# Reordering of the ScalarE mixer step and of VectorE's waits around the shared z / C·B PSUM bank

A Trainium2 kernel in raw Bass, reviewed for correctness before it was run.

## The reference

~~~python
import jax, jax.numpy as jnp
from jax import lax
import numpy as np
D_MODEL = 1024
BATCH = 1
SEQ = 2048
DEPTH = 1
N_META = 16
EXPAND = 2
D_MIX = EXPAND * D_MODEL
POOL_WINDOWS = (2, 4, 8, 16)
N_POOL_GROUPS = len(POOL_WINDOWS)
D_POOL = D_MIX // 4
POOL_GROUP = D_POOL // N_POOL_GROUPS
MAX_WINDOW = max(POOL_WINDOWS)
D_SSM = D_MIX - D_POOL
SSM_HEAD_DIM = 64
N_SSM_HEADS = D_SSM // SSM_HEAD_DIM
N_SSM_GROUPS = 4
HEADS_PER_GROUP = N_SSM_HEADS // N_SSM_GROUPS
D_STATE = 128
CONV_WIDTH = 4
CHUNK = 128
D_XBC = D_SSM + 2 * N_SSM_GROUPS * D_STATE
D_IN_PROJ = D_POOL + D_SSM + D_XBC + N_SSM_HEADS
META_PAD = (-N_META) % CHUNK
D_FF = 4 * D_MODEL
EPS = 1e-5
kernel_name = "hymba_pool_ssd_hybrid"
def rms_norm(x, w):
    x32 = x.astype(jnp.float32)
    y = x32 * lax.rsqrt(jnp.mean(x32 * x32, axis=-1, keepdims=True) + EPS)
    return (y * w.astype(jnp.float32)).astype(x.dtype)
def pool_mixer(u, pool_w, pool_scale):
    bsz, L, _ = u.shape
    ug = u.astype(jnp.float32).reshape(bsz, L, N_POOL_GROUPS, POOL_GROUP)
    csum = jnp.cumsum(ug, axis=1)
    cp = jnp.pad(csum, ((0, 0), (MAX_WINDOW, 0), (0, 0), (0, 0)))
    pos = jnp.arange(L)
    pooled = []
    for gi, w in enumerate(POOL_WINDOWS):
        win_sum = cp[:, MAX_WINDOW:, gi] - cp[:, MAX_WINDOW - w:MAX_WINDOW - w + L, gi]
        count = jnp.minimum(pos + 1, w).astype(jnp.float32)[None, :, None]
        pooled.append(win_sum / count - ug[:, :, gi])
    pooled = jnp.stack(pooled, axis=2)
    mixed = jnp.einsum('blgc,gcd->blgd', pooled, pool_w.astype(jnp.float32))
    out = mixed.reshape(bsz, L, D_POOL) * pool_scale.astype(jnp.float32)
    return out.astype(u.dtype)
def causal_dwconv(x, w, b):
    y = lax.conv_general_dilated(
        x, w[:, None, :].astype(x.dtype), window_strides=(1,),
        padding=[(CONV_WIDTH - 1, 0)], dimension_numbers=('NWC', 'WIO', 'NWC'),
        feature_group_count=x.shape[-1])
    return y + b.astype(x.dtype)
def ssd_chunked(xs, dt, a, bs, cs):
    bsz, T = xs.shape[:2]
    nc = T // CHUNK
    G, R, P, N = N_SSM_GROUPS, HEADS_PER_GROUP, SSM_HEAD_DIM, D_STATE
    x = xs.reshape(bsz, nc, CHUNK, G, R, P)
    d = dt.reshape(bsz, nc, CHUNK, G, R)
    bc = bs.reshape(bsz, nc, CHUNK, G, N)
    cc = cs.reshape(bsz, nc, CHUNK, G, N)
    a_cs = jnp.cumsum(d * a, axis=2)
    xdt = x * d[..., None]
    causal = jnp.tril(jnp.ones((CHUNK, CHUNK), dtype=bool))
    seg = a_cs[:, :, :, None] - a_cs[:, :, None, :]
    decay = jnp.exp(jnp.where(causal[None, None, :, :, None, None], seg, -jnp.inf))
    cb = jnp.einsum('bclgn,bcsgn->bclsg', cc, bc)
    y_diag = jnp.einsum('bclsgr,bcsgrp->bclgrp', cb[..., None] * decay, xdt)
    decay_to_end = jnp.exp(a_cs[:, :, -1:] - a_cs)
    states = jnp.einsum('bclgn,bclgr,bclgrp->bcgrpn', bc, decay_to_end, xdt)
    chunk_decay = jnp.exp(a_cs[:, :, -1])
    def step(carry, inp):
        st, dec = inp
        return carry * dec[..., None, None] + st, carry
    init = jnp.zeros((bsz, G, R, P, N), dtype=xs.dtype)
    _, prev = lax.scan(step, init, (jnp.moveaxis(states, 1, 0), jnp.moveaxis(chunk_decay, 1, 0)))
    prev = jnp.moveaxis(prev, 0, 1)
    y_off = jnp.einsum('bclgn,bcgrpn,bclgr->bclgrp', cc, prev, jnp.exp(a_cs))
    return (y_diag + y_off).reshape(bsz, T, G, R, P)
def ssd_mixer(z, xbc, dt_raw, conv_w, conv_b, dt_bias, a_log, d_skip, ssm_norm_w):
    bsz, L, _ = z.shape
    G, R, P, N = N_SSM_GROUPS, HEADS_PER_GROUP, SSM_HEAD_DIM, D_STATE
    T = L + META_PAD
    xbc_p = jnp.pad(xbc, ((0, 0), (META_PAD, 0), (0, 0)))
    dt_p = jnp.pad(dt_raw, ((0, 0), (META_PAD, 0), (0, 0)))
    xbc_c = jax.nn.silu(causal_dwconv(xbc_p, conv_w, conv_b)).astype(jnp.float32)
    valid = (jnp.arange(T) >= META_PAD)[None, :, None]
    dt = jnp.where(valid, jax.nn.softplus(dt_p.astype(jnp.float32) + dt_bias.astype(jnp.float32)), 0.0)
    xs = xbc_c[..., :D_SSM].reshape(bsz, T, G, R, P)
    bs = xbc_c[..., D_SSM:D_SSM + G * N].reshape(bsz, T, G, N)
    cs = xbc_c[..., D_SSM + G * N:].reshape(bsz, T, G, N)
    a = -jnp.exp(a_log.astype(jnp.float32)).reshape(G, R)
    y = ssd_chunked(xs, dt.reshape(bsz, T, G, R), a, bs, cs)
    y = y + d_skip.astype(jnp.float32).reshape(G, R)[..., None] * xs
    y = y[:, META_PAD:].reshape(bsz, L, G, R * P)
    y = y * jax.nn.silu(z.astype(jnp.float32).reshape(bsz, L, G, R * P))
    y = y * lax.rsqrt(jnp.mean(y * y, axis=-1, keepdims=True) + EPS)
    y = y * ssm_norm_w.astype(jnp.float32).reshape(G, R * P)
    return y.reshape(bsz, L, D_SSM).astype(z.dtype)
def setup_inputs(seed: int = 0) -> dict:
    key = jax.random.key(seed)
    ks = jax.random.split(key, 20)
    f32 = jnp.float32
    nrm = lambda k, shape, s: jax.random.normal(k, shape, f32) * s
    dt0 = jnp.exp(jax.random.uniform(ks[8], (DEPTH, N_SSM_HEADS), f32, np.log(1e-3), np.log(1e-1)))
    return {
        "x": nrm(ks[0], (BATCH, SEQ, D_MODEL), 1.0),
        "meta": nrm(ks[1], (N_META, D_MODEL), 1.0),
        "norm_mix_w": 1.0 + nrm(ks[2], (DEPTH, D_MODEL), 0.05),
        "w_in": nrm(ks[3], (DEPTH, D_MODEL, D_IN_PROJ), D_MODEL ** -0.5),
        "pool_w": nrm(ks[4], (DEPTH, N_POOL_GROUPS, POOL_GROUP, POOL_GROUP), POOL_GROUP ** -0.5),
        "pool_scale": 1.0 + nrm(ks[5], (DEPTH, D_POOL), 0.1),
        "conv_w": nrm(ks[6], (DEPTH, CONV_WIDTH, D_XBC), CONV_WIDTH ** -0.5),
        "conv_b": nrm(ks[7], (DEPTH, D_XBC), 0.02),
        "dt_bias": dt0 + jnp.log(-jnp.expm1(-dt0)),
        "a_log": jnp.log(jax.random.uniform(ks[9], (DEPTH, N_SSM_HEADS), f32, 1.0, 16.0)),
        "d_skip": 1.0 + nrm(ks[10], (DEPTH, N_SSM_HEADS), 0.1),
        "ssm_norm_w": 1.0 + nrm(ks[11], (DEPTH, D_SSM), 0.05),
        "w_out": nrm(ks[12], (DEPTH, D_MIX, D_MODEL), D_MIX ** -0.5),
        "norm_ffn_w": 1.0 + nrm(ks[13], (DEPTH, D_MODEL), 0.05),
        "w_ff1": nrm(ks[14], (DEPTH, D_MODEL, D_FF), D_MODEL ** -0.5),
        "w_ff2": nrm(ks[15], (DEPTH, D_FF, D_MODEL), D_FF ** -0.5),
        "norm_f_w": 1.0 + nrm(ks[16], (D_MODEL,), 0.05),
    }
def reference(x, meta, norm_mix_w, w_in, pool_w, pool_scale, conv_w, conv_b, dt_bias, a_log,
              d_skip, ssm_norm_w, w_out, norm_ffn_w, w_ff1, w_ff2, norm_f_w):
    bsz = x.shape[0]
    h = jnp.concatenate(
        [jnp.broadcast_to(meta[None].astype(x.dtype), (bsz, N_META, D_MODEL)), x], axis=1)
    for i in range(DEPTH):
        hn = rms_norm(h, norm_mix_w[i])
        proj = jnp.einsum('bld,de->ble', hn, w_in[i])
        u = proj[..., :D_POOL]
        z = proj[..., D_POOL:D_POOL + D_SSM]
        xbc = proj[..., D_POOL + D_SSM:D_POOL + D_SSM + D_XBC]
        dt_raw = proj[..., D_POOL + D_SSM + D_XBC:]
        y_pool = pool_mixer(u, pool_w[i], pool_scale[i])
        y_ssm = ssd_mixer(z, xbc, dt_raw, conv_w[i], conv_b[i], dt_bias[i], a_log[i],
                          d_skip[i], ssm_norm_w[i])
        y = jnp.concatenate([y_pool, y_ssm], axis=-1)
        h = h + jnp.einsum('ble,ed->bld', y, w_out[i])
        hn = rms_norm(h, norm_ffn_w[i])
        ff = jnp.square(jax.nn.relu(jnp.einsum('bld,df->blf', hn, w_ff1[i])))
        h = h + jnp.einsum('blf,fd->bld', ff, w_ff2[i])
    out = rms_norm(h, norm_f_w)
    return out[:, N_META:]
_drawn_inputs = setup_inputs
def setup_inputs(seed=0):
    import zlib
    import numpy as np
    out = dict(_drawn_inputs(seed))
    spreads = {}
    factors = {'meta': 2.752, 'conv_b': 2.846}
    for name, (base, spread) in spreads.items():
        noise = np.random.default_rng([zlib.crc32(name.encode()), seed]).standard_normal(out[name].shape)
        drawn = base * np.exp(spread * noise) if base else spread * noise
        out[name] = __import__('jax').numpy.asarray(drawn.astype(out[name].dtype))
    for name, factor in factors.items():
        out[name] = (out[name] * factor).astype(out[name].dtype)
    return out
~~~

## The kernel before

This version failed with a data race:

~~~text
PsumBankConflict: PSUM bank conflict (core 0): Activation READ(bank3) and the earlier DVE READ(bank3) both use PSUM bank 3, partitions 0-31, and nothing orders them: the earlier instruction is DVE instruction #129 and engine Activation is only synchronized with DVE instructions through #128. Two engines may not access one 2048-byte PSUM bank within the same 32-partition quadrant at the same time, reads included and whether or not their bytes overlap (here partitions 0-127 on DVE and 0-127 on Activation): the bank is one single-ported RAM per partition and the hardware does not arbitrate. On trn2 the NEFF runs to completion and NRT reports TRAINIUM_NC_ERROR_TYPE_PSUM_COLLISION (NRT_EXEC_COMPLETED_WITH_ERR, code 1004), a colliding read can return corrupted data and a colliding Activation or DVE write is mostly dropped; measured for every pairing of a PE write, an Activation read or write and a DVE read or write in one block, clean across quadrants and across banks. Order the two with a semaphore wait, or put them on different banks. (neuron-cc's scheduler fences such pairs, in a pass concourse does not run; Tile serializes the accesses to each PSUM bank.)
Prior Instruction I-7538 : DVE TensorTensor wait:S[exp_ready]>=R[DVE_tmp_7534] out=[dt.float32@E_49_set:[[768, 128], [1, 768]]] in=[dt.float32@E_49_set:[[768, 128], [1, 768]], dt.float32@bank3_set+384:[[512, 128], [0, 6], [1, 128]]] op=AluOpType.mult  update:S[g_ready]++1
[cut]
~~~

Parts that the change does not touch are left out, as marked.

~~~python
from contextlib import ExitStack
import concourse.bass as bass
from concourse import mybir
P = 128
D_MODEL, SEQ, N_META = 1024, 2048, 16
D_POOL, D_SSM, HEAD = 512, 1536, 64
GROUPS, HEADS_PER_GROUP = 4, 6
HEADS = GROUPS * HEADS_PER_GROUP
GW = HEADS_PER_GROUP * HEAD
D_FF = 4096
EPS = 1e-5
FAR = -1e30
COL_Z, COL_X = D_POOL, D_POOL + D_SSM
COL_B = COL_X + D_SSM
COL_C = COL_B + GROUPS * P
COL_DT = COL_C + GROUPS * P
TB = 512
BLOCKS = SEQ // TB
CH = TB // P
KT = D_MODEL // P
CONV_TILES = (D_SSM + 2 * GROUPS * P) // P
STEPS = GROUPS * CH
UNITS_G = 8
U_POOL = GROUPS * UNITS_G
U_OUT = U_POOL + D_POOL // P
U_FF = U_OUT + 16
UNITS = U_FF + 64
RING = 4
QUADS = UNITS // RING
UPS = U_OUT + 32
OUT_ORDER = (2, 3, 4, 5, 0, 1, 6, 7)
H_TILES_AFTER = (1, 2, 3, 4)
NEXT_TILES = ((0, 1), (2,), (3,), (4,), (5,), (6,), (7,), ())
F32 = mybir.dt.float32
F32R = mybir.dt.float32r
ALU = mybir.AluOpType
ACT = mybir.ActivationFunctionType
F_PAR = 5 * TB + 16
F_Z = 2 * F_PAR - 16
F_SIZE = F_Z + 3 * TB
F_NORM_W, F_JUNK = CH * D_MODEL, CH * D_MODEL + 1024
POOL_STEPS = 2 + STEPS + STEPS
DVE_STEPS = 94
# ... lines 44 to 68 left out
def build(nc, x, meta, norm_mix_w, w_in, pool_w, pool_scale, conv_w, conv_b, dt_bias, a_log,
          d_skip, ssm_norm_w, w_out, norm_ffn_w, w_ff1, w_ff2, norm_f_w, out):
    ctx = ExitStack()
    with ctx:
        def sb(name, shape, dt=F32):
            return ctx.enter_context(nc.sbuf_tensor(name, shape, dt))
        def sem(name):
            return ctx.enter_context(nc.semaphore(name))
# ... lines 77 to 89 left out
        F = sb("F", [P, F_SIZE])
# ... lines 91 to 93 left out
        E = nc.alloc_sbuf_tensor_at("E", [P, HEADS_PER_GROUP, P], F32, offset=T_lo_at)
# ... lines 95 to 101 left out
        S = sb("S", [P, GROUPS, GW])
# ... lines 103 to 119 left out
        NB = CH * HEADS
# ... lines 121 to 134 left out
        bank = [ctx.enter_context(nc.psum_tensor(f"bank{i}", [P, 512], F32)) for i in range(4)]
        decay_ps = ctx.enter_context(nc.psum_tensor("bank45", [P, 2, 512], F32))
        bank += [decay_ps[:, 0, :], decay_ps[:, 1, :]]
        bank += [ctx.enter_context(nc.psum_tensor(f"bank{i}", [P, 512], F32)) for i in (6, 7)]
        W_CONV, W_BIAS, W_NMIX, W_NFFN, W_PSC, W_NSSM = 0, 80, 100, 108, 116, 120
# ... lines 140 to 183 left out
        ab_ps = sig("ab_ps", STEPS)
        zc_ps = sig("zc_ps", STEPS)
        xb_ready = sig("xb_ready", STEPS)
        exp_ready = sig("exp_ready", STEPS)
        zs_ready = sig("zs_ready", STEPS)
        xw_ready = sig("xw_ready", STEPS)
        g_ready = sig("g_ready", STEPS)
# ... lines 191 to 229 left out
        TILES = 16
# ... lines 231 to 250 left out
        def softplus_rest(steps, rows, n, chunks):
            R, N = slice(0, rows), slice(0, n)
# ... lines 253 to 560 left out
        def mixer_plan():
            for g in range(1, GROUPS + 1):
                for c in range(CH):
                    n = g * UNITS_G + 2 * c
                    n1, n2 = (n, n + 1) if g < GROUPS else (None, U_POOL + c)
                    yield (g - 1) * CH + c, g - 1, c, n1, n2
        with nc.Block() as block:
            @block.sync
# ... lines 569 to 611 left out
            def _(pool):
# ... lines 613 to 618 left out
                with pool.Fori(0, BLOCKS) as b:
                    steps.base, steps.n = b * POOL_STEPS, 0
                    quads = b * QUADS
                    for n in range(UNITS_G):
                        low_part(pool, quads, n + 2)
                    for q, g, c, n1, n2 in mixer_plan():
                        if n1 is not None:
                            low_part(pool, quads, n1 + 2)
                        if q:
                            inverse_root(b, rsy[:, :], ssy[:, :], ssy_ready, q, rsy_ready, 1)
# ... lines 629 to 659 left out
            def _(act):
                def evac(b, n):
# ... lines 662 to 672 left out
                        hist_read.wait(act, b, sum(conv_tile(m) is not None for m in range(n + 1)))
                        nc.scalar.activation(hist[:, ct, :], ps[:, TB - 3:TB], ACT.Copy)
                        nc.scalar.activation(pre[:, s, 3:3 + TB], ps, ACT.Copy
                                             ).then_inc(up_evac.sem, 1)
                    elif n < U_POOL:
                        nc.scalar.activation(pre[:, s, 0:TB], ps, ACT.Tanh, scale=0.5)
                        nc.scalar.activation(acc[:, s, 0:TB], ps, ACT.Copy, scale=0.5
                                             ).then_inc(up_evac.sem, 1)
                    else:
                        nc.scalar.activation(pre[:, s, 16:16 + TB], ps, ACT.Copy
                                             ).then_inc(up_evac.sem, 1)
                def tanh(b, n):
                    if n is None or conv_tile(n) is None:
                        return
                    k = sum(conv_tile(m) is not None for m in range(n + 1))
                    tap_ready.wait(act, b, k)
                    nc.scalar.activation(pre[:, n % 2, 0:TB], acc[:, n % 2, 0:TB], ACT.Tanh
                                         ).then_inc(th_ready.sem, 1)
                def norm_tile(b, i, weight):
                    k = i % KT
                    hn_ps.wait(act, b, i + 1)
                    nc.scalar.activation(hnT_hi[:, k, :], bank[2 + k % 2][:, :], ACT.Copy,
                                         scale=par[:, weight + k:weight + k + 1]
                                         ).then_inc(hn_hi.sem, 1)
                def y_high(b, q):
                    g, c = divmod(q, CH)
                    yT_ps.wait(act, b, q + 1)
                    for i in range(3):
                        w = par[:, W_NSSM + 3 * g + i:W_NSSM + 3 * g + i + 1]
                        last = nc.scalar.activation(T_hi[:, 4 + 3 * g + i, c * P:(c + 1) * P],
                                                    bank[2][:, i * P:(i + 1) * P], ACT.Copy,
                                                    scale=w)
                    last.then_inc(yT_hi.sem, 1)
                def y_norm(b, q):
                    rsy_ready.wait(act, b, q + 1)
                    nc.scalar.activation(y[:, :], y[:, :], ACT.Copy, scale=rsy
                                         ).then_inc(yn_ready.sem, 1)
                def y_squares(b, q):
                    gated.wait(act, b, q + 1)
                    rsy_ready.wait(act, b, q)
                    yn_ready.wait(act, b, q)
                    nc.scalar.activation(yo[:, :], y[:, :], ACT.Square, scale=GW ** -0.5,
                                         accum_out=ssy[:, :]
                                         ).then_inc(ssy_ready.sem, 1)
                def negated_sums(b, g):
                    nc.scalar.activation(seg_s[0:56, g % 2, :],
                                         ones[0:56, :].unsqueeze(1).to_broadcast([56, CH, P]),
                                         ACT.Copy, scale=in_group[:, g:g + 1])
                    acsT_lo_ready.wait(act, b, 1)
                    nc.scalar.activation(seg_s[64:120, g % 2, :], acsT[:, :].bitcast(F32), ACT.Copy,
                                         scale=not_group[:, g:g + 1]
                                         ).then_inc(seg_s_ready.sem, 1)
                def sums(b, src, dst, i):
                    sumsq.wait(act, b, i)
                    nc.scalar.activation(squares[:, 0:src.shape[1]], src, ACT.Square,
                                         scale=D_MODEL ** -0.5, accum_out=dst
                                         ).then_inc(sumsq.sem, 1)
                with act.Fori(0, BLOCKS) as b:
                    quads = b * QUADS
                    dtT_ps.wait(act, b, 1)
                    nc.scalar.activation(win_tmp[0:HEADS, 0:TB], bank[2][0:HEADS, :], ACT.Copy
                                         ).then_inc(dtT_ready.sem, 1)
                    for n in range(UNITS_G):
                        high_part(act, quads, n + 2)
                        evac(b, n)
                        tanh(b, n - 1 if n else None)
                        if n == 1:
                            nv_ready.wait(act, b, 1)
                            nc.scalar.activation(ev[:, :], nv[:, :], ACT.Exp
                                                 ).then_inc(ev_ready.sem, 1)
                        if n == 7:
                            acs_ready.wait(act, b, 1)
                            nc.scalar.activation(ea[:, :], acs[:, :], ACT.Exp)
                            nc.scalar.activation(cd[:, :], alast[:, :], ACT.Exp)
                            nc.scalar.activation(dte[:, :], dte[:, :], ACT.Exp
                                                 ).then_inc(gains_ready.sem, 1)
                    pending = None
                    for q, g, c, n1, n2 in mixer_plan():
                        if q == 0:
                            acsT_ps.wait(act, b, 1)
                            nc.scalar.activation(acsT[0:HEADS, :], bank[3][0:HEADS, :], ACT.Copy
                                                 ).then_inc(acsT_hi_ready.sem, 1)
                            negated_sums(b, 0)
                        if n1 is not None:
                            high_part(act, quads, n1 + 2)
                            evac(b, n1)
                            tanh(b, pending)
                        ab_ps.wait(act, b, q + 1)
                        ydiag_ps.wait(act, b, q)
                        nc.scalar.activation(
                            E[:, :, :].rearrange("p (j r) l -> p j (r l)", j=2),
                            decay_ps[:, :, 0:GW], ACT.Exp).then_inc(exp_ready.sem, 1)
                        if c == 0 and g + 1 < GROUPS:
                            negated_sums(b, g + 1)
                        xb_ps.wait(act, b, q + 1)
                        state_ps.wait(act, b, q)
                        ty_ready.wait(act, b, q)
                        xw_ready.wait(act, b, q)
                        nc.scalar.activation(xb[:, :], bank[2][:, :], ACT.Copy
                                             ).then_inc(xb_ready.sem, 1)
                        if q:
                            y_squares(b, q - 1)
                        tanh(b, n1)
                        zc_ps.wait(act, b, q + 1)
                        gated.wait(act, b, q)
                        nc.scalar.activation(zs[:, :], bank[3][:, 0:GW], ACT.Copy
                                             ).then_inc(zs_ready.sem, 1)
                        high_part(act, quads, n2 + 2)
                        if q:
                            y_norm(b, q - 1)
                        evac(b, n2)
                        if q:
                            y_high(b, q - 1)
                        pending = n2
                    y_squares(b, STEPS - 1)
                    for d in range(2):
                        for u in range(8):
                            high_part(act, quads, U_OUT + d * 8 + u + 2)
                            if d == 0 and u == 0:
                                y_norm(b, STEPS - 1)
                            if d == 0 and u < 2:
                                for i in (2 * u, 2 * u + 1):
                                    mix_ps.wait(act, b, i + 1)
                                    nc.scalar.activation(T_hi[:, i, :], bank[2 + i % 2][:, :],
                                                         ACT.Copy,
                                                         scale=par[:, W_PSC + i:W_PSC + i + 1]
                                                         ).then_inc(mix_hi.sem, 1)
                            if d == 0 and u == 2:
                                y_high(b, STEPS - 1)
                            if d == 1 and u in H_TILES_AFTER:
                                norm_tile(b, H_TILES_AFTER.index(u), W_NFFN)
                            if d == 1 and u >= CH:
                                t = u - CH
                                if t == 0:
                                    down_add.wait(act, b, 4)
                                sums(b, h[:, t, 0:512], ss2[:, 0, t:t + 1], t)
                    for k in range(4, KT):
                        norm_tile(b, k, W_NFFN)
                    down_add.wait(act, b, 8)
                    for t in range(CH):
                        sums(b, h[:, t, 512:1024], ss2[:, 1, t:t + 1], CH + t)
                    for hf in range(2):
                        with act.Fori(0, 4) as i:
                            for r in range(RING):
                                n = U_FF + r
                                qi = quads + hf * 8 + i
                                high_part(act, qi, n + 2)
                                k = b * UPS + i * RING + (hf * 16 + U_OUT + r)
                                act.wait_ge(up_out.sem, k + 1)
                                act.wait_ge(unit_done.sem, RING * qi + (n + 1))
                                nc.scalar.activation(pre[:, r % 2, 0:TB], bank[r % 2][:, :],
                                                     ACT.Relu).then_inc(up_evac.sem, 1)
                                act.wait_ge(up_evac.sem, k + 3)
                                nc.scalar.activation(
                                    T_hi[:, bass.ds(i * RING + r, 1), :].rearrange(
                                        "p a t -> p (a t)"),
                                    pre[:, r % 2, 0:TB], ACT.Square).then_inc(ff_hi.sem, 1)
                        for d in range(2):
                            for kp in range(8):
                                high_part(act, quads, U_FF + hf * 32 + 16 + d * 8 + kp + 2)
                                if hf == 0:
                                    continue
                                if d == 0 and kp < CH:
                                    if kp == 0:
                                        next_loaded.wait(act, b, 16)
                                    sums(b, xn[:, kp, :], ss[:, kp:kp + 1], 2 * CH + kp)
                                if d == 0 and kp >= CH:
                                    rstd_ready.wait(act, b, 1)
                                    t = kp - CH
                                    nc.scalar.activation(xn[:, t, :], xn[:, t, :], ACT.Copy,
                                                         scale=rstd[:, t:t + 1]
                                                         ).then_inc(xn_ready.sem, 1)
                                if d == 1:
                                    for k in NEXT_TILES[kp]:
                                        norm_tile(b, KT + k, W_NMIX)
                    for t in range(CH):
                        down_add.wait(act, b, 21 + t)
                        sums(b, h[:, t, :], ssf[:, t:t + 1], 3 * CH + t)
            @block.tensor
            def _(pe):
                def up_unit(s, k0=0, k1=KT):
                    k3 = "p (k c) -> p k c"
                    whi = w_hi[:, s, :].rearrange(k3, c=P)
                    wlo = w_lo[:, s, :].rearrange(k3, c=P)
                    for k in range(k0, k1):
                        for j, (w, t) in enumerate(((whi, hnT_hi), (whi, hnT_lo), (wlo, hnT_hi))):
                            mm = nc.tensor.matmul(bank[s][:, :], w[:, k, :], t[:, k, :],
                                                  start=(k == 0 and j == 0),
                                                  stop=(k == KT - 1 and j == 2))
                    if k1 == KT:
                        mm.then_inc(unit_done.sem, 1)
                def unit(b, n, k0=0, k1=KT):
                    w_lo_ready.wait(pe, b, n + 1)
                    up_evac.wait(pe, b, n - 1)
                    up_unit(n % 2, k0, k1)
                def down_unit(b, u, kp, bank_free):
                    s = u % 2
                    k3 = "p (k c) -> p k c"
                    whi = w_hi[:, s, :].rearrange(k3, c=512)
                    wlo = w_lo[:, s, :].rearrange(k3, c=512)
                    for t in range(CH):
                        if u == 0:
                            bank_free(t)
                        for kk in range(2):
                            tok = slice(t * P, (t + 1) * P)
                            hi, lo = T_hi[:, 2 * kp + kk, tok], T_lo[:, 2 * kp + kk, tok]
                            for j, (a, w) in enumerate(((hi, whi), (hi, wlo), (lo, whi))):
                                mm = nc.tensor.matmul(bank[4 + t][:, :], a, w[:, kk, :],
# ... lines 881 to 892 left out
                def slot1(b, q, g, c):
# ... lines 894 to 898 left out
                    if c == 0:
                        seg_s_ready.wait(pe, b, g + 1)
                    exp_ready.wait(pe, b, q)
                    for j in range(2):
                        nc.tensor.matmul(
# ... lines 904 to 921 left out
                    g_ready.wait(pe, b, q)
                    zs_ready.wait(pe, b, q)
                    if c == 0:
                        up_out.wait(pe, b, (g + 1) * UNITS_G)
# ... lines 926 to 928 left out
                    nc.tensor.matmul(bank[3][:, GW:GW + P], group_tile(g, 0)[:, cols],
                                     group_tile(g, 1)[:, cols], start=True, stop=True
                                     ).then_inc(zc_ps.sem, 1)
                def y_offset(b, q, g, c):
                    state_ready.wait(pe, b, q)
# ... lines 934 to 953 left out
                with pe.Fori(0, BLOCKS) as b:
# ... lines 955 to 963 left out
                    for n in range(UNITS_G):
# ... lines 965 to 981 left out
                        if n == 7:
# ... lines 983 to 987 left out
                            mm.then_inc(acsT_ps.sem, 1)
                    for q, g, c, n1, n2 in mixer_plan():
                        if n1 is not None:
                            unit(b, n1)
                        if q:
                            slot3(b, q - 1)
# ... lines 994 to 999 left out
                    def after_mixer(t):
                        if t == 0:
                            exp_ready.wait(pe, b, STEPS)
                        elif t == 2:
                            gated.wait(pe, b, STEPS)
# ... lines 1005 to 1079 left out
            def _(dve):
# ... lines 1081 to 1095 left out
                def finish(b, n):
# ... lines 1097 to 1116 left out
                    steps.link(nc.vector.tensor_copy(phist[:, i, :], pre[:, s, TB:TB + 16]))
                    E_ = TB + 16
                    res = F[:, i * TB:(i + 1) * TB]
                    cur, first = pre[:, s, :], 0
                    bufs = [acc[:, s, :], win_tmp[:, :], acc[:, s, :]]
                    for lev in range(i + 1):
                        sh = 1 << lev
                        lo = first + sh
                        if lev == i:
                            steps.link(nc.vector.tensor_tensor(res, cur[:, 16:E_],
                                                               cur[:, 16 - sh:E_ - sh], ALU.add))
                        else:
                            dst = bufs[lev]
                            steps.link(nc.vector.tensor_tensor(dst[:, lo:E_], cur[:, lo:E_],
                                                               cur[:, first:E_ - sh], ALU.add))
                            cur, first = dst, lo
                    nc.vector.scalar_tensor_tensor(res, res, 1.0 / (2 << i), pre[:, s, 16:E_],
                                                   ALU.mult, ALU.subtract
                                                   ).then_inc(up_out.sem, 1)
                def norm_low(b, i, weight):
                    k = i % KT
                    hn_hi.wait(dve, b, i + 1)
                    nc.vector.scalar_tensor_tensor(
                        hnT_lo[:, k, :], bank[2 + k % 2][:, :],
                        par[:, weight + k:weight + k + 1], hnT_hi[:, k, :].bitcast(F32),
                        ALU.mult, ALU.subtract).then_inc(hn_lo.sem, 1)
                def y_finish(b, q):
                    g = q // CH
                    ydiag_ps.wait(dve, b, q + 1)
                    ty_ready.wait(dve, b, q + 1)
                    yT_ps.wait(dve, b, q)
                    ssy_ready.wait(dve, b, q)
                    zs_ready.wait(dve, b, q + 1)
                    steps.link(nc.vector.tensor_tensor(y[:, :], bank[6][:, 0:GW], ty[:, :],
                                                       ALU.add))
                    nc.vector.tensor_tensor(y[:, :], y[:, :], zs[:, :], ALU.mult
                                            ).then_inc(gated.sem, 1)
                    state_ps.wait(dve, b, q + 1)
                    scd_ready.wait(dve, b, q + 1)
                    nc.vector.tensor_tensor(S[:, g, :], bank[7][:, 0:GW], S[:, g, :], ALU.add
                                            ).then_inc(state_ready.sem, 1)
                def y_low(b, q):
                    g, c = divmod(q, CH)
                    yT_hi.wait(dve, b, q + 1)
                    for i in range(3):
                        w = par[:, W_NSSM + 3 * g + i:W_NSSM + 3 * g + i + 1]
                        cols = slice(c * P, (c + 1) * P)
                        last = nc.vector.scalar_tensor_tensor(
                            T_lo[:, 4 + 3 * g + i, cols], bank[2][:, i * P:(i + 1) * P], w,
                            T_hi[:, 4 + 3 * g + i, cols].bitcast(F32), ALU.mult, ALU.subtract)
                    last.then_inc(yT_lo.sem, 1)
                with dve.Fori(0, BLOCKS) as b:
                    steps.base, steps.n = b * DVE_STEPS, 0
                    for n in range(UNITS_G):
                        taps(b, n)
                        if n == 0:
                            dt_raw.wait(dve, b, 1)
                            steps.link(nc.vector.tensor_tensor(
                                v[:, :].rearrange("p (c h) -> p c h", h=HEADS),
                                bank[3][:, 0:NB].rearrange("p (c h) -> p c h", h=HEADS),
                                dtb[:, :].unsqueeze(1).to_broadcast([P, CH, HEADS]), ALU.add))
                            nc.vector.scalar_tensor_tensor(nv[:, :], v[:, :], -1.0, v[:, :],
                                                           ALU.mult, ALU.min
                                                           ).then_inc(nv_ready.sem, 1)
                        if n == 3:
                            ev_ready.wait(dve, b, 1)
                            softplus_rest(steps, P, NB, CH).then_inc(dA_ready.sem, 1)
                        if n == 7:
                            cs_ready.wait(dve, b, 1)
                            steps.link(nc.vector.tensor_copy(acs[:, :], bank[2][:, 128:128 + NB]))
                            steps.link(nc.vector.tensor_copy(alast[:, :],
                                                             bank[2][:, 256:256 + NB]))
                            nc.vector.tensor_tensor(dte[:, :], alast[:, :], acs[:, :],
                                                    ALU.subtract).then_inc(acs_ready.sem, 1)
                        if n:
                            finish(b, n - 1)
                    pending = UNITS_G - 1
                    for q, g, c, n1, n2 in mixer_plan():
                        if c == 0:
                            finish(b, pending)
                        if q == 0:
                            acsT_hi_ready.wait(dve, b, 1)
                            nc.vector.tensor_tensor(acsT[32:32 + HEADS, :], bank[3][0:HEADS, :],
                                                    acsT[0:HEADS, :].bitcast(F32), ALU.subtract
                                                    ).then_inc(acsT_lo_ready.sem, 1)
                            acsT_lo_ready.wait(dve, b, 1)
                            for k in range(CH):
                                nc.vector.tensor_tensor(
                                    seg_l[0:56, k, :, :],
                                    acsT[:, k * P:(k + 1) * P].bitcast(F32).unsqueeze(1
                                        ).to_broadcast([56, HEADS_PER_GROUP, P]),
                                    head_of[:, 0:HEADS_PER_GROUP].unsqueeze(2).to_broadcast(
                                        [56, HEADS_PER_GROUP, P]), ALU.mult
                                    ).then_inc(seg_l_ready.sem, 1)
                            gains_ready.wait(dve, b, 1)
                            steps.link(nc.vector.tensor_tensor(dtw[:, :], dtt[:, :], dte[:, :],
                                                               ALU.mult))
                        taps(b, n1)
                        if q:
                            y_finish(b, q - 1)
                        zc_ps.wait(dve, b, q + 1)
                        exp_ready.wait(dve, b, q + 1)
                        nc.vector.tensor_tensor(
                            E[:, :, :], E[:, :, :],
                            bank[3][:, GW:GW + P].unsqueeze(1).to_broadcast(
                                [P, HEADS_PER_GROUP, P]), ALU.mult).then_inc(g_ready.sem, 1)
                        xb_ready.wait(dve, b, q + 1)
                        nc.vector.tensor_tensor(by_head(xdt[:, :]), by_head(xb[:, 0:GW]),
                                                per_head(dtt, c, g), ALU.mult)
                        nc.vector.tensor_tensor(by_head(xw[:, :]), by_head(xb[:, 0:GW]),
                                                per_head(dtw, c, g), ALU.mult
                                                ).then_inc(xw_ready.sem, 1)
                        if c:
                            finish(b, pending)
                        finish(b, n1)
                        yoff_ps.wait(dve, b, q + 1)
                        ty_ready.wait(dve, b, q)
                        nc.vector.tensor_tensor(by_head(yo[:, :]), by_head(bank[7][:, 0:GW]),
                                                per_head(ea, c, g), ALU.mult
                                                ).then_inc(yo_ready.sem, 1)
                        taps(b, n2)
                        if q:
                            y_low(b, q - 1)
                        pending = n2
                    y_finish(b, STEPS - 1)
                    finish(b, pending)
                    for i in range(4):
                        mix_hi.wait(dve, b, i + 1)
                        nc.vector.scalar_tensor_tensor(
                            T_lo[:, i, :], bank[2 + i % 2][:, :],
                            par[:, W_PSC + i:W_PSC + i + 1], T_hi[:, i, :].bitcast(F32),
                            ALU.mult, ALU.subtract).then_inc(mix_lo.sem, 1)
                    y_low(b, STEPS - 1)
                    def down_sum(b, d, first, of_ffn):
                        n_ps = first // 4 * 3
                        for t in range(CH):
                            if t < CH - 1:
                                down_ps.wait(dve, b, n_ps + t + 1)
                            else:
                                unit_done.wait(dve, b, U_OUT + 8 + 2 * first
                                               + 16 * (first // 8))
                            hs = h[:, t, d * 512:(d + 1) * 512]
                            if of_ffn:
                                ins = nc.vector.scalar_tensor_tensor(
                                    hs, bank[4 + t][:, :], r2[:, t:t + 1], hs, ALU.mult, ALU.add)
                            else:
                                ins = nc.vector.tensor_tensor(hs, bank[4 + t][:, :], hs, ALU.add)
                            ins.then_inc(down_add.sem, 1)
                    h_loaded.wait(dve, b, 16)
                    down_sum(b, 0, 0, False)
                    for k in range(4):
                        norm_low(b, k, W_NFFN)
                    down_sum(b, 1, 4, False)
                    for k in range(4, KT):
                        norm_low(b, k, W_NFFN)
                    sumsq.wait(dve, b, 2 * CH)
                    steps.link(nc.vector.scalar_tensor_tensor(r2[:, :], ss2[:, 0, :], EPS,
                                                              ss2[:, 1, :], ALU.add, ALU.add))
                    nc.vector.reciprocal(r2[:, :], r2[:, :]).then_inc(r2_ready.sem, 1)
                    for hf in range(2):
                        with dve.Fori(0, 4) as i:
                            for r in range(RING):
                                k = b * UPS + i * RING + (hf * 16 + U_OUT + r)
                                m = b * 32 + i * RING + (hf * 16 + r + 1)
                                s = r % 2
                                dve.wait_ge(up_evac.sem, k + 3)
                                nc.vector.tensor_tensor(acc[:, s, 0:TB], pre[:, s, 0:TB],
                                                        pre[:, s, 0:TB], ALU.mult
                                                        ).then_inc(ff_sq.sem, 1)
                                dve.wait_ge(ff_sq.sem, m)
                                dve.wait_ge(ff_hi.sem, m)
                                slot = (slice(None), bass.ds(i * RING + r, 1), slice(None))
                                nc.vector.tensor_tensor(
                                    T_lo[slot].rearrange("p a t -> p (a t)"), acc[:, s, 0:TB],
                                    T_hi[slot].rearrange("p a t -> p (a t)").bitcast(F32),
                                    ALU.subtract).then_inc(up_out.sem, 1)
                        for d in range(2):
                            down_add.wait(dve, b, 8 + hf * 8 + d * 4)
                            r2_ready.wait(dve, b, 1)
                            if hf == 1 and d == 1:
                                for k in range(KT):
                                    norm_low(b, KT + k, W_NMIX)
                            down_sum(b, d, 8 + hf * 8 + d * 4, True)
                    rstd_ready.wait(dve, b, 2)
                    wf_loaded.wait(dve, b, 16)
                    down_add.wait(dve, b, 24)
                    for t in range(CH):
                        nc.vector.scalar_tensor_tensor(
                            h[:, t, :], h[:, t, :], rstd[:, t:t + 1],
                            F[:, F_NORM_W:F_NORM_W + D_MODEL], ALU.mult, ALU.mult
                            ).then_inc(out_ready.sem, 1)
                    assert steps.n == DVE_STEPS, steps.n
_INS = ['x', 'meta', 'norm_mix_w', 'w_in', 'pool_w', 'pool_scale', 'conv_w', 'conv_b', 'dt_bias',
        'a_log', 'd_skip', 'ssm_norm_w', 'w_out', 'norm_ffn_w', 'w_ff1', 'w_ff2', 'norm_f_w']
def kernel(**inputs):
    import numpy as np
    import concourse.bacc as bacc
    from concourse.bass_utils import run_bass_kernel_spmd
    nc = bacc.Bacc("TRN2", target_bir_lowering=False, num_devices=1,
                   dynamic_dma_scratch_size=1024)
    arrays, args = {}, []
    for name in _INS:
        a = np.ascontiguousarray(inputs[name])
        arrays[f"in_{name}"] = a
        args.append(nc.dram_tensor(f"in_{name}", a.shape, mybir.dt.from_np(a.dtype),
                                   kind="ExternalInput").ap())
    args.append(nc.dram_tensor("out", (1, SEQ, D_MODEL), F32, kind="ExternalOutput").ap())
# ... lines 1324 to 1327 left out
~~~

## The change

Each mixer step puts the transposed gate z and the C·B product side by side in bank 3. ScalarE copies the gate out to `zs`, and VectorE multiplies the decay matrix `E` by the product straight from PSUM. The change makes the two readers take turns: ScalarE copies `zs` as soon as `xb` is out, and VectorE starts its multiply after `zs_ready`. The squares and the tanh move behind the copy so that VectorE waits as little as possible.

~~~diff
--- before.py
+++ after.py
@@ -769,15 +769,15 @@
                         ty_ready.wait(act, b, q)
                         xw_ready.wait(act, b, q)
                         nc.scalar.activation(xb[:, :], bank[2][:, :], ACT.Copy
                                              ).then_inc(xb_ready.sem, 1)
-                        if q:
-                            y_squares(b, q - 1)
-                        tanh(b, n1)
                         zc_ps.wait(act, b, q + 1)
                         gated.wait(act, b, q)
                         nc.scalar.activation(zs[:, :], bank[3][:, 0:GW], ACT.Copy
                                              ).then_inc(zs_ready.sem, 1)
+                        if q:
+                            y_squares(b, q - 1)
+                        tanh(b, n1)
                         high_part(act, quads, n2 + 2)
                         if q:
                             y_norm(b, q - 1)
                         evac(b, n2)
@@ -1213,10 +1213,9 @@
                                                                ALU.mult))
                         taps(b, n1)
                         if q:
                             y_finish(b, q - 1)
-                        zc_ps.wait(dve, b, q + 1)
-                        exp_ready.wait(dve, b, q + 1)
+                        zs_ready.wait(dve, b, q + 1)
                         nc.vector.tensor_tensor(
                             E[:, :, :], E[:, :, :],
                             bank[3][:, GW:GW + P].unsqueeze(1).to_broadcast(
                                 [P, HEADS_PER_GROUP, P]), ALU.mult).then_inc(g_ready.sem, 1)
~~~

## The check

The check is the build for the chip, then a run in the instruction-level simulator with its race detector on. The run must end, and the outputs must be finite and agree with the reference within bounds. The ways it can end:

A. it passes
B. a data race: two accesses to the same memory (SBUF, PSUM or DRAM) that nothing orders, a PSUM bank conflict among them
C. a semaphore race: a wait that different increments can meet, or an increment or clear that is not ordered with a wait and can change what the wait sees
D. deadlock or hang: instructions wait on each other for ever, whether the build finds the cycle, the simulator stops, or the run times out
E. NaN or inf turns up in an output or on the way
F. wrong values: finite, but they differ from the reference by more than the check allows
G. a read of memory that was never written or still holds another tile's data, or an access out of bounds
H. the build refuses the kernel: no space, an operand or instruction that the hardware rules do not allow, or a check of the builder such as low-precision accumulation
I. the chip stops the program with an error

## The review, before the run

**Bank 3, the place repaired.** The Trainium skill's PSUM page says that two engines may not touch one bank in the same quadrant at once, reads included.
- ScalarE's `zs` copy waits `zc_ps` q+1. VectorE's multiply now waits `zs_ready.wait(dve, b, q + 1)`.
- PE's next write waits `g_ready.wait(pe, b, q)` and `zs_ready.wait(pe, b, q)`. The chain is zc(q), zs(q), g(q), zc(q+1), with no overlap left.
- At q=0 the `acsT` reads of bank 3 come first. `negated_sums` waits `acsT_lo_ready`, and PE waits `seg_s_ready` at c==0 before it writes zc.

**Dropped waits.** `exp_ready` is implied, because exp precedes the `zs` copy in ScalarE's in-order stream. `zc_ps` is implied through ScalarE. `norm_low` already relies on this kind of transitive order: it waits only `hn_hi` before it reads the bank.

**Deadlock.**
- `zs`(q) needs `gated` q. That comes from `y_finish(q-1)`, which stands before the multiply on VectorE.
- `y_finish(q-1)` needs `ssy_ready` q-1 and `zs_ready` q, both from ScalarE's step q-1.
- zc(q) needs g(q-1) and zs(q-1). At c==0 it also needs `up_out` (g+1)*8, which `finish(b, pending)` supplies at the head of VectorE's step.
- `tanh(b, n1)` needs `taps(b, n1)`, which is earlier on VectorE. No cycle is visible.

**Counts.** No increment was added or removed. The single `zs` buffer is safe: `gated.wait(act, b, q)` follows the last read of zs(q-1).

**y, ssy, rsy.** `y_squares` keeps its three waits. `y_finish` waits `ssy_ready` and `yT_ps` before it rewrites `y`.

**yo, the place to trust least.** `y_squares(q-1)` uses `yo` as its throwaway full-size output (`nc.scalar.activation(yo[:, :], y[:, :], ACT.Square, ...)`). It runs in ScalarE's step q. VectorE writes the same buffer in its step q (`by_head(yo[:, :])`), behind only `yoff_ps` q+1 and `ty_ready` q.
- The Pool reader of yo(q-1) is covered: `y_finish` waits `ty_ready`, and `gated` then precedes `y_squares`.
- The two writes need VectorE to have seen something that ScalarE does after `y_squares(q-1)`. Before the yo write, step q waits on `zs_ready` q+1 and `xb_ready` q+1. Both now precede `y_squares(q-1)` in ScalarE's stream.
- If zs had stayed behind `y_squares`, the new `zs_ready` wait would have ordered the pair. Moving the squares after the copy gives that up.
- When n1 is a conv unit, `finish(b, n1)` presumably waits `th_ready`, and that tanh is issued after the squares. This would cover many of the steps up to q=11.
- For q=12..15, n1 is None, so there is no tanh. `finish(b, pending)` concerns a unit evacuated in step q-1. `ssy_ready` has been waited only to q-1.
- `ty_ready` q comes from Pool's previous step. It cannot depend on `ssy_ready` q, since `gated` q depends on it.
- The remaining cover would be `yoff_ps`, if PE transposed y(q-1) (behind `yn_ready` q) before `y_offset(q)`. That part of the PE loop is not shown.
- VectorE does yo before `taps(b, n2)`, and ScalarE does `evac(b, n2)` before `y_high(b, q - 1)`. This suggests the order y_offset, transposes, which gives no cover.

At q=12, yo(12) and the squares of step 11 therefore look unordered. The old version had the same hole, but it stopped at its first bank-3 conflict around VectorE instruction 129.

**Other overlays and banks.** `E` lies over low `T_lo` tiles. VectorE rewrites those only after `y_finish(STEPS-1)` has waited `ydiag_ps`. In bank 2, the `xb` copy, the transposed y, `y_high` and `y_low` keep their order. Shapes, dtypes, allocation and arithmetic are unchanged.

Chances: A 37%, B 51%, C 2%, D 4%, E 1%, F 2%, G 1%, H 1%, I 1%.

Forecast: B.

## The result

The version failed with a data race.

~~~text
RaceCondition: Single-core race (core 0)
WRITE(yo) without proper synchronization with prior op WRITE(yo) which is Activation instruction #132, but this WRITE is only synchronized with Activation instructions through #131.
Prior Instruction I-2420 : ACT Activation wait:S[yn_ready]>=R[Activation_tmp_2288] out=[dt.float32@yo_set:[[384, 128], [1, 384]], dt.float32@small_set+32:[[40, 128], [1, 1]]] in=[dt.float32@y_set:[[384, 128], [1, 384]], 0, 0.05103103630798288, 0] func=ActivationFunctionType.Square  update:S[ssy_ready]++1
Current Instruction I-7699 : DVE TensorTensor wait:S[ty_ready]>=R[DVE_tmp_7647] out=[dt.float32@yo_set:[[384, 128], [1, 384]]] in=[dt.float32@bank7_set:[[512, 128], [1, 384]], dt.float32@ea_set+72:[[96, 128], [1, 6], [0, 64]]] op=AluOpType.mult  update:S[yo_ready]++1
~~~

## The repair

A later version passed the same check. Against the failing version:

~~~diff
--- before.py
+++ after.py
@@ -1224,18 +1224,19 @@
                                                 per_head(dtt, c, g), ALU.mult)
                         nc.vector.tensor_tensor(by_head(xw[:, :]), by_head(xb[:, 0:GW]),
                                                 per_head(dtw, c, g), ALU.mult
                                                 ).then_inc(xw_ready.sem, 1)
                         if c:
                             finish(b, pending)
                         finish(b, n1)
                         yoff_ps.wait(dve, b, q + 1)
                         ty_ready.wait(dve, b, q)
+                        ssy_ready.wait(dve, b, q)
                         nc.vector.tensor_tensor(by_head(yo[:, :]), by_head(bank[7][:, 0:GW]),
                                                 per_head(ea, c, g), ALU.mult
                                                 ).then_inc(yo_ready.sem, 1)
                         taps(b, n2)
                         if q:
                             y_low(b, q - 1)
                         pending = n2
                     y_finish(b, STEPS - 1)
                     finish(b, pending)
~~~

## Why

**The fault.** Two engines write the scratch buffer `yo`, and in at least one mixer step nothing orders the two writes.

ScalarE uses it as the throwaway full-size output of the squares: `nc.scalar.activation(yo[:, :], y[:, :], ACT.Square, ...)`. In mixer step q that is `y_squares(b, q - 1)`. VectorE puts the inter-chunk term there in the same step: `nc.vector.tensor_tensor(by_head(yo[:, :]), by_head(bank[7][:, 0:GW]), ...)`.

**Which trip.** In the earlier version's report `bank3_set+384` equals `GW`, so the offsets count elements. `ea_set+72` in a (chunk, head) layout of 24 heads is chunk 3, group 0. That is q = 3 with n1 = 14 and n2 = 15, provided that `per_head`, which lies in left-out lines, indexes the way `v` is viewed. The prior write is then `y_squares(b, 2)`, issued in ScalarE's step 3.

**The order of events.**
1. After the change, ScalarE's step runs the `xb` copy, the `zs` copy, `y_squares(b, q - 1)`, then `tanh(b, n1)`.
2. VectorE's new `zs_ready.wait(dve, b, q + 1)` shows it everything on ScalarE through the `zs` copy and nothing later.
3. The message says VectorE is ordered through Activation #131 and the squares are #132. The instruction straight before the squares is the `zs` copy, so the numbers fit.
4. Of VectorE's other printed waits before the `yo` write, `xb_ready` q+1 is earlier still. `ssy_ready` was waited only to q-1, in `y_finish(b, q - 1)`, while the squares in question raise it to q. `y_finish(b, q - 1)` waits `ty_ready` q before it raises `gated` q, which these squares wait for, so `ty_ready` q comes before them.
5. `yoff_ps` q+1 and `finish(b, n1)` did not carry VectorE past #131 either, as the message shows.

Point 5 fits the unit layout. There are 20 conv tiles among the 32 units before the pool units. `F_PAR = 5 * TB + 16` and `F_SIZE = F_Z + 3 * TB` suggest five conv and three gate units in a group of eight. Unit 14 is probably a gate unit, for which `tanh(b, n1)` issues nothing. The mapping itself is in left-out lines.

**What the change did.** The bank 3 ordering that it set out to add appears sound. The passing version keeps it, and this run reports no bank conflict. Moving `y_squares` behind the `zs` copy, however, put the squares beyond the semaphore that VectorE now waits on. With the squares left before the copy, `zs_ready` would have covered them (not run).

The earlier version's printed waits do not order the pair either, since it waited neither `zs_ready` q+1 nor `ssy_ready` q before this write. Its run stopped on the bank conflict, so whether it held the same race is not run.

**The repair.** The single added line, `ssy_ready.wait(dve, b, q)` before the `yo` write, removes the race. The q-th increment of a block comes from `y_squares(b, q - 1)` itself, through `.then_inc(ssy_ready.sem, 1)`, so VectorE now starts after those squares have completed. At q = 0 it asks for no increment of the current block. The counts agree: 15 squares inside the loop and one after it make 16, which is `STEPS`.

The wait adds no cycle. The squares need `gated` q, which VectorE raises in `y_finish(b, q - 1)`, earlier in its own stream. The opposite hazard was already closed, provided that `ty_ready` is raised after `yo` has been read, which lies in left-out lines: `y_finish` waits `ty_ready` before it raises `gated`, and the squares wait `gated`. This is a cure by a true completion order, and the version with it passed.

The evidence does not settle which later trips would also have raced, nor what values this version would have given.

## On a chip

It could do harm on a chip: the engines run in parallel, and the Trainium skill's architecture page calls unsynchronised access to the same memory a real hazard. If the squares landed on or after VectorE's write and before `yo` was read, `yo` would hold squares in place of the inter-chunk term and `y` would be wrong. Whether the timing would ever bring that about is not run; VectorE has several instructions to do first.

## The review in hindsight

The forecast, the buffer and the two writes were right. The deciding step was to ask what VectorE had seen of ScalarE after `y_squares(q-1)`: "Both now precede `y_squares(q-1)` in ScalarE's stream", together with "`ssy_ready` has been waited only to q-1".

One step was loose. The review said that the tanh "would cover many of the steps up to q=11", which the run does not contradict, but it then named a race only "At q=12". By the element offset in the report it came at q=3. The printed constants gave a warning: 20 conv tiles against 32 units leaves 12 units without that tanh, and `F_PAR` and `F_SIZE` point to three of them in each group of eight. The plan gives n1 = 14 at q=3, so steps before q=12 deserved the same doubt.

The reserve about `yoff_ps` was fair, since that part of the PE loop is left out. The run shows it gave no cover at the reported step.

## What to carry to other kernels

When instructions on one engine are moved past a semaphore increment, list every buffer that the moved instructions read or write, throwaway outputs included, and ask which wait on the other engines still covers them. A wait on a semaphore proves nothing about instructions that stand after its increment in that engine's stream. Check the count as well as the name: a wait on the right semaphore one count short orders the previous trip, not this one. Do not let a conditional instruction stand in for the order in trips that do not issue it.
